# A change to a kernel

A Trainium2 kernel in raw Bass for eight cores. Each change is traced through the code before it is run; then its result is given, and at the end why.

## The inputs

From the reference program:

~~~python
D_MODEL = 1024
BATCH = 4
SEQ = 4096
DEPTH = 1
CONV_DIM = D_MODEL
CONV_GROUPS = 8
CONV_K = 3
MLSTM_HEADS = 4
MLSTM_DQK = 128
MLSTM_DV = 256
MLSTM_DIM = MLSTM_HEADS * MLSTM_DV
CHUNK = 128
D_FF = 2816
N_MOD = 6
EPS = 1e-6
IN_SIZES = (CONV_DIM, CONV_DIM, CONV_DIM,
            MLSTM_HEADS * MLSTM_DQK, MLSTM_HEADS * MLSTM_DQK,
            MLSTM_DIM, MLSTM_DIM, MLSTM_HEADS, MLSTM_HEADS,
            D_MODEL, D_MODEL)
N_IN = 3 * CONV_DIM + 2 * MLSTM_HEADS * MLSTM_DQK + 2 * MLSTM_DIM + 2 * MLSTM_HEADS + 2 * D_MODEL
F_GATE_OFFSET = 3 * CONV_DIM + 2 * MLSTM_HEADS * MLSTM_DQK + 2 * MLSTM_DIM + MLSTM_HEADS
kernel_name = "hybrid_conv_mlstm_adaln_block"
def setup_inputs(seed: int = 0) -> dict:
    key = jax.random.key(seed)
    ks = jax.random.split(key, 20)
    f32 = jnp.float32
    nrm = lambda k, shape, scale: jax.random.normal(k, shape, f32) * scale
    b_in = nrm(ks[6], (DEPTH, N_IN), 0.01)
    f_bias = jnp.linspace(3.0, 6.0, MLSTM_HEADS, dtype=f32)
    b_in = b_in.at[:, F_GATE_OFFSET:F_GATE_OFFSET + MLSTM_HEADS].add(f_bias)
    return {
        "x": nrm(ks[0], (BATCH, SEQ, D_MODEL), 1.0),
        "c": nrm(ks[1], (BATCH, D_MODEL), 1.0),
        "w_ada": nrm(ks[2], (DEPTH, D_MODEL, N_MOD * D_MODEL), 0.5 * D_MODEL ** -0.5),
        "b_ada": nrm(ks[3], (DEPTH, N_MOD * D_MODEL), 0.01),
        "g_norm_mix": 1.0 + nrm(ks[4], (DEPTH, D_MODEL), 0.05),
        "w_in": nrm(ks[5], (DEPTH, D_MODEL, N_IN), D_MODEL ** -0.5),
        "b_in": b_in,
        "conv_mix_w": nrm(ks[7], (DEPTH, CONV_K, CONV_DIM), CONV_K ** -0.5),
        "mlstm_head_g": 1.0 + nrm(ks[8], (DEPTH, MLSTM_HEADS, MLSTM_DV), 0.05),
        "w_proj_conv": nrm(ks[9], (DEPTH, CONV_DIM, D_MODEL), CONV_DIM ** -0.5),
        "w_proj_mlstm": nrm(ks[10], (DEPTH, MLSTM_DIM, D_MODEL), MLSTM_DIM ** -0.5),
        "w_out": nrm(ks[11], (DEPTH, D_MODEL, D_MODEL), D_MODEL ** -0.5),
        "g_norm_ffn": 1.0 + nrm(ks[12], (DEPTH, D_MODEL), 0.05),
        "w_up": nrm(ks[13], (DEPTH, D_MODEL, 2 * D_FF), D_MODEL ** -0.5),
        "conv_ffn_w": nrm(ks[14], (DEPTH, CONV_K, D_FF), CONV_K ** -0.5),
        "w_down": nrm(ks[15], (DEPTH, D_FF, D_MODEL), D_FF ** -0.5),
        "g_final": 1.0 + nrm(ks[16], (D_MODEL,), 0.05),
    }
~~~

## The kernel

This version passes the check below. Parts that the changes do not touch are left out, as marked.

~~~python
import numpy as np
import concourse.bass as bass
import concourse.mybir as mybir
from concourse.bass_utils import run_bass_kernel_spmd
from contextlib import ExitStack
F32 = mybir.dt.float32
BF16 = mybir.dt.bfloat16
AF = mybir.ActivationFunctionType
ALU = mybir.AluOpType
AX = mybir.AxisListType
D = 1024
DFF = 2816
# ... lines 13 to 15 left out
NFF = 22
HAL = 4
# ... lines 18 to 24 left out
PC_B, PC_ADA, PC_GMIX, PC_GFFN, PC_CW, PC_CWF, PC_GH, PC_BG, PC_FLAG, PC_C = 0, 56, 104, 112, 120, 144, 210, 218, 226, 227
NPC = 235
SH1, SH2 = 0, 24
KS = [(0, 8), (8, 8), (16, 6)]
CHUNKS = [[(C0 - HAL, HAL, 2048 - HAL)] + [(C0 + i * 128, 128, 2048 + i * 128) for i in range(8)],
# ... lines 30 to 36 stand in the diff
XSEQ = [(c * 128, PLAST if c == NPF - 1 else 128) for c in range(NPF)] + [(2048 - HAL, HAL)] + [(2048 + i * 128, 128) for i in range(8)]
XBUF = [n % 10 for n in range(NPF)] + [n % 6 for n in range(9)]
def group_of(kind, st, c):
    return next(g for g, cs in enumerate(GROUPS[kind][st]) if c in cs)
def chunks_in(st, t0, n):
    return [c for c, (a, p, _) in enumerate(CHUNKS[st]) if a < t0 + n and t0 < a + p]
def groups_in(kind, st, t0, n):
    return sorted({group_of(kind, st, c) for c in chunks_in(st, t0, n)})
def blocks_in(st, c):
    t0, p, _ = CHUNKS[st][c]
# ... lines 47 to 51 left out
def mix_orders(st):
    nb, nch = len(TBS[st]), NCH[st]
    fill, at, t = [], {}, 0.0
# ... lines 55 to 107 left out
    order = lambda v: [x for _, x in sorted(v, key=lambda e: e[0])]
    return pe, order(act), order(dve)
MIX = [mix_orders(0), mix_orders(1)]
QSEQ = [("G0", 2), ("q", 0), ("G1", 2), ("q", 1), ("G2", 2), ("q", 2), ("G3", 2), ("q", 3), ("G4", 2), ("G5", 2)]
KSEQ = [[("G0", 0), ("k", 0), ("G1", 0), ("k", 1), ("G2", 0), ("k", 2), ("G3", 0), ("k", 3), ("G4", 0), ("state", 0)],
# ... lines 113 to 128 stand in the diff
def weight_tiles():
    out = {}
    for n in (2, 3, 0, 1):
        out["ada", n] = ("w_ada", n * TW, 8, 512)
    out["k", 0] = ("w_in", IN_K, 8, 512)
    for st in range(2):
# ... lines 135 to 167 left out
WT = weight_tiles()
# ... lines 169 to 177 left out
    def up(self, fam, *key, n=1):
        self.total[fam] = self.total.get(fam, 0) + n
        self.value[(fam,) + key] = self.total[fam]
        return self.sem(fam), n
    def at(self, fam, *key):
        return self.sem(fam), (1 if self.known is None else self.known[(fam,) + key])
# ... lines 184 to 189 left out
class Banks:
    def __init__(self, known):
        self.known, self.at, self.held, self.n, self.kept = known, {}, {}, 0, set()
    def _own(self, b, name, freed):
        before = self.held.get(b)
        self.held[b] = (freed,) + name
        return [before] if before else []
    def take(self, name, freed):
        b = self.n
        while b in self.kept:
            b = (b + 1) % 8
        self.n = (b + 1) % 8
        self.at[name] = b
        return b, self._own(b, name, freed)
# ... lines 204 to 208 left out
        self.at[name] = b
# ... lines 210 to 212 left out
        self.at[name] = b
        return b, self._own(b, name, freed)
    def of(self, name):
        return 0 if self.known is None else self.known[name]
class Slots:
# ... lines 218 to 222 left out
    def before(self, n):
# ... lines 224 to 234 left out
    K = Ctx()
    K.nc = nc
    dram = lambda name, shape, kind="ExternalInput": nc.dram_tensor(name, list(shape), F32, kind=kind).ap()
    K.dr = {n: dram(n, s) for n, s in (
        ("xin", [4096, D]), ("pcol", [128, NPC]), ("bada_row", [1, 2048]), ("b_row", [1, 1536]), ("g_final", [1, D]),
        ("w_gate", [128, 64]), ("w_ada", [128, 12 * TW]), ("w_in", [128, 16 * TW]), ("w_proj_conv", [128, 2 * TW]),
        ("w_proj_mlstm", [128, 2 * TW]), ("w_out", [128, 2 * TW]), ("w_up_a", [128, 8 * DFF]), ("w_up_g", [128, 8 * DFF]),
        ("w_down", [128, 2 * 22 * 512]))}
    K.dr["y"] = dram("y", [2048, D], kind="ExternalOutput")
    with ExitStack() as es:
        K.T = Tally(nc, es, known and known["sem"])
        K.P = Banks(known and known["bank"])
        K.S = Slots(known and known["slot"])
# ... lines 248 to 254 left out
def layout(K, es):
# ... lines 256 to 258 left out
    K.identb = sb("identb", [128, 128], BF16)
    K.identf = sb("identf", [128, 128])
    K.maskf = sb("maskf", [128, 128])
    K.onesf = sb("onesf", [128, 128])
    K.onesb = sb("onesb", [128, 128], BF16)
    K.pcol = sb("pcol_t", [128, NPC])
    K.modc = sb("modc", [128, 48])
    K.G1 = sb("G1", [128, 8])
    K.G2 = sb("G2", [128, 8])
    K.bqs = sb("bqs", [128, 4])
    K.scol = sb("scol", [128, 8], BF16)
    K.scolbc = sb("scolbc", [128, 8, 128], BF16)
    K.wgate = sb("wgate", [128, 8, 8], BF16)
    K.gt1bc = sb("gt1bc", [128, D], BF16)
    K.gt2bc = sb("gt2bc", [128, D], BF16)
    K.gfinbc = sb("gfinbc", [128, D])
    K.bvbc = sb("bvbc", [128, D], BF16)
    K.C32 = sb("C32", [128, 4, 257])
    K.Cb = sb("Cb", [128, 4, 257], BF16)
    K.mcarry = sb("mcarry", [1, 4])
    K.uhalo = sb("uhalo", [128, 8, 2])
    K.ahalo = sb("ahalo", [128, NFF, 2])
    K.wslot = [sb(f"wslot{i}", [128, 8, 512], BF16) for i in range(NSLOT)]
    K.xt = [sb(f"xt{i}", [128, D])[:] for i in range(2)]
    K.xnb = [sb(f"xnb{i}", [128, D], BF16) for i in range(4)]
    K.sqj = sb("sqj", [128, D], BF16)
    K.stat = sb("stat", [128, 3 * 72])
    K.sml = [sb(f"sml{i}", [128, 12]) for i in range(2)]
    K.gmt = {n: sb("gm_" + n, [128, 64]) for n in ("abs", "e", "logf", "alpha", "b", "tmp", "wG", "sold", "dmin", "wGp")}
    K.gmr = {n: sb("gr_" + n, [1, 72]) for n in ("arow", "grow", "mb", "mp", "sold")}
    K.acol = sb("gm_acol", [128, 1])
    K.graw = sb("graw", [128, 16, 8])
    K.graws = sb("graws", [128, 9, 8])
    K.psum = es.enter_context(nc.psum_tensor("psum", [128, 8, 512], F32))
# ... lines 293 to 298 left out
    def at(region, o, shape, dt=F32):
        n = 1
        for s_ in shape[1:]:
            n *= s_
        b0 = off[region] + o
        if dt == BF16:
            v = flat[0:shape[0], b0 // 4:b0 // 4 + n // 2].bitcast(BF16)
        else:
            v = flat[0:shape[0], b0 // 4:b0 // 4 + n]
        if len(shape) == 3:
            v = v.rearrange("p (a b) -> p a b", b=shape[2])
        elif len(shape) == 4:
            v = v.rearrange("p (a b c) -> p a b c", b=shape[2], c=shape[3])
        return v
    K.hT = at("A", 0, [128, 8, NTP], BF16)
    K.sgoT = at("B", 0, [128, 8, NTP], BF16)
    K.qT = at("C", 0, [128, 4, NTP], BF16)
    K.kT = at("C", 8320, [128, 4, NTP], BF16)
    K.zT = at("C", 0, [128, 8, NTP], BF16)
    K.ktok = at("D", 0, [128, 9, 512], BF16)
    K.vaug = at("D", 9216, [128, 9, 4, 257], BF16)
    K.ycT = at("E", 0, [128, 8, NTP], BF16)
    K.x1 = at("D", 0, [128, 8, D])
    K.xt = K.xt + [at("C", i * 4096, [128, D]) for i in range(4)] + [at("A", i * 4096, [128, D]) for i in range(4)]
    K.xs = at("F", 0, [128, NTP])
    K.u = at("F", 4160, [128, NTP + 2])
    K.t3 = at("F", 8336, [128, NTP])
    K.sgf = [at("F", 0, [128, NTP]), at("F", 8336, [128, NTP])]
    K.Sm = [at("F", 12512 + i * 1024, [128, 4, 128], BF16) for i in range(2)]
    K.Xs = at("F", 14560, [128, 4, 257])
    K.sg = [at("F", i * 2080, [128, NTP], BF16) for i in range(2)]
    K.zc = [at("F", 4160 + i * 4160, [128, NTP]) for i in range(2)]
    K.badabc = at("F", 18688, [128, 512])
    K.act = ([at("B", j * 2080, [128, NTP], BF16) for j in range(8)] + [at("C", j * 2080, [128, NTP], BF16) for j in range(8)]
             + [at("F", j * 2080, [128, NTP], BF16) for j in range(6)])
    K.as_ = [at("F", 12480 + i * 4168, [128, NTP + 2]) for i in range(2)]
    K.t3f = [at("E", 16640 - 8320 + i * 4160, [128, NTP]) for i in range(2)]
    K.xnp = [at("D", i * 2048, [128, D], BF16) for i in range(13)] + [at("E", i * 2048, [128, D], BF16) for i in range(3)]
    K.kwp = at("B", 0, [128, 16, 512], BF16)
    K.hTp = [at("F", i * 8192, [128, 8, 512], BF16) for i in range(2)]
    K.MT = at("F", 0, [128, 8, 512], BF16)
    K.nsb = at("F", 16384, [128, 512])
    K.shn = [at("F", 18432 + i * 2048, [128, 512]) for i in range(2)]
    K.bkbc = at("E", 3 * 2048, [128, 512], BF16)
    def wv(key):
        _, _, kc, ncol = WT[key]
        i = K.S.place[key]
        return K.wslot[i][:].rearrange("p k n -> p (k n)")[:, 0:kc * ncol].rearrange("p (k n) -> p k n", n=ncol)
    K.wv = wv
    K.row = lambda n, c, w=1: K.gmr[n][0:1, c * 4:(c + w) * 4]
    names = ([("p", c) for c in range(NPF)] + [("f", st, i) for st in range(2) for i in range(NCH[st])]
             + [("h2", st, c) for st in range(2) for c in range(NCH[st])] + [("y", st, c) for st in range(2) for c in range(8)])
    K.stat_of = {n: i * 3 for i, n in enumerate(names)}
    seq = ([(("f", 0, i), i % 4) for i in range(9)] + [(("hm", 0, c), c % 4) for c in range(9)]
           + [(("h2", 0, c), (9 + c) % 4) for c in range(9)] + [(("f", 1, c), (18 + c) % 4) for c in range(8)]
           + [(("hm", 1, c), c % 4) for c in range(8)] + [(("h2", 1, c), (26 + c) % 4) for c in range(8)])
    K.xnb_of, K.xnb_before, held = {}, {}, {}
    for name, i in seq:
        K.xnb_of[name] = i
        K.xnb_before[name] = held.get(i)
        held[i] = name
    K.xt_of, K.xt_before, held = {}, {}, {0: ("f", 0, 6), 1: ("f", 0, 7)}
    for n, name in enumerate([("r", 0, c) for c in range(9)] + [("f", 1, c) for c in range(8)] + [("r", 1, c) for c in range(8)]):
# ... lines 362 to 367 stand in the diff
        return ("D", st, c, 1)
    return ("tr", kind, st, group_of(kind, st, c), 7)
def pe_program(K):
    pe, T, P, S, psum = K.nc.tensor, K.T, K.P, K.S, K.psum
    def freed(olds):
        for o in olds:
            ev = T.at(*o)
            if T.new("pe", ev):
                pe.wait_ge(*ev)
    def weights(key, gated=None):
        ev = T.at(f"w{S.place[key]}", *key) if gated is None else T.at("gated", *key)
# ... lines 379 to 383 left out
        b, olds = P.take(("ada", n), "dve_out")
# ... lines 385 to 389 left out
    def ada_bcast(n):
        w = weights(("ada", n))
        b, olds = P.take(("ada", n), "dve_out")
        freed(olds)
        for k in range(8):
            ins = pe.matmul(psum[:, b, :], lhsT=K.scolbc[:, k, :], rhs=w[:, k, :], start=(k == 0), stop=(k == 7))
        ins.then_inc(*T.up("psum", "ada", n))
    def ada(n):
# ... lines 398 to 407 stand in the diff
                ins = pe.matmul(psum[:, b, c:c + p], lhsT=a[0:p, k * 128:(k + 1) * 128], rhs=K.identb[0:p, 0:p], start=True, stop=True)
                c += p
# ... lines 410 to 416 stand in the diff
        t0, n = TBS[st][i]
        b, olds = P.take(name + (i,), freed_by)
        freed(olds)
        for k in range(8):
            need_h(kind, st, t0, n, k)
            ins = pe.matmul(psum[:, b, 0:n], lhsT=w[:, k, col0:col0 + 128], rhs=K.hT[:, k, t0:t0 + n], start=(k == 0), stop=(k == 7))
        ins.then_inc(*T.up("psum", *name, i))
    def unit_h(kind, name, st, key, col0, freed_by, blocks=None):
# ... lines 425 to 434 left out
        b, olds = P.take(("kp", c), "dve_out")
# ... lines 436 to 447 left out
    def stage_gates(st):
        b, olds = P.take(("gs", st), "dve_out")
        freed(olds)
        for c, (t0, p, _) in enumerate(CHUNKS[st]):
# ... lines 452 to 454 left out
        ins.then_inc(*T.up("psum", "gs", st))
# ... lines 456 to 503 left out
        b, olds = P.take(("sn",), "dve_out")
# ... lines 505 to 520 left out
    def values(st, c, half):
        t0, p, _ = CHUNKS[st][c]
        w = weights(("v", st, half))
        b, olds = P.take(("v", st, c, half), "dve_out")
# ... lines 525 to 538 left out
    def mem_K(st, c):
        t0, p, _ = CHUNKS[st][c]
        b, olds = P.take(("K", st, c), "dve_out")
# ... lines 542 to 546 left out
    def mem_A(st, c):
        t0, p, _ = CHUNKS[st][c]
        b, olds = P.take(("S", st, c), "dve_out")
# ... lines 550 to 554 left out
    def mem_X(st, c, pair):
        t0, p, _ = CHUNKS[st][c]
        xb, olds = P.take2(("X", st, c, pair), "act_out")
        freed(olds)
        for ev in (T.at("dve_out", "v", st, c, 1), T.at("dve_out", "S", st, c), T.at("Cb", st, c)):
# ... lines 560 to 568 left out
        ev = T.at("dve_out", "K", st, c)
# ... lines 570 to 576 left out
    def mem_D(st, c, half):
        t0, p, _ = CHUNKS[st][c]
        hm = K.xnb[K.xnb_of["hm", st, c]]
        b, olds = P.take(("D", st, c, half), "dve_out")
# ... lines 581 to 649 left out
    def out_proj(st):
        for kind, c in OUT_PE[st]:
# ... lines 652 to 654 left out
            t0, p, _ = CHUNKS[st][c]
# ... lines 656 to 663 left out
                            pe.wait_ge(*ev)
                    ins = pe.matmul(psum[0:p, b, :], lhsT=K.zT[:, k, t0:t0 + p], rhs=w[:, k, :], start=(k == 0), stop=(k == 7))
                ins.then_inc(*T.up("psum", "out", st, c, i))
        for i in range(2):
# ... lines 668 to 674 stand in the diff
            blocks = (range(1), range(1, nb), range(nb))[part]
            key = ("u" + kind, st, j // 4)
            unit_h("h2", key[:1] + (st, j), st, key, (j % 4) * 128, "act_out" if kind == "a" else "dve_out", blocks)
            if part > 0 and (j % 4 == 3 or j == NFF - 1):
                S.free(key, "psum", *key[:1], st, j, nb - 1)
    def down(st):
        main = [c for c in range(NCH[st]) if CHUNKS[st][c][1] == 128]
# ... lines 682 to 741 left out
def act_program(K):
    act, T, P, psum, pcol, modc = K.nc.scalar, K.T, K.P, K.psum, K.pcol, K.modc
    def col(i):
        return pcol[:, i:i + 1]
    def norm(name, src, written, p):
        s = K.stat_of[name]
# ... lines 748 to 756 stand in the diff
            act.wait_ge(*T.at("psum", "gp", g * 4 - 5))
        transp(("p", g), K.hTp[g % 2], 0, sum(XSEQ[c][1] for c in range(g * 4, g * 4 + 4)), K.G1, SH1)
    def group_cols(kind, st, g):
        cs = GROUPS[kind][st][g]
        return CHUNKS[st][cs[0]][0], sum(CHUNKS[st][c][1] for c in cs)
# ... lines 762 to 767 left out
    def evac(name, st, i, out, func, **kw):
        t0, n = TBS[st][i]
        act.activation(out=out[:, t0:t0 + n], in_=psum[:, P.of(name + (i,)), 0:n], func=func, **kw)._wait_ge(*T.at("psum", *name, i)).then_inc(*T.up("act_out", *name, i))
# ... lines 771 to 776 left out
    def gate_step(kind, st):
        ng = NGC[st] * 4
        gm, gr = K.gmt, K.gmr
        if kind == "G0":
            act.activation(out=gm["e"][:, 0:ng], in_=gm["abs"][:, 0:ng], func=AF.Exp, scale=-1.0)._wait_ge(*T.at("gate", "abs", st)).then_inc(*T.up("gate_act", "e", st))
            act.activation(out=gm["e"][:, 0:ng], in_=gm["e"][:, 0:ng], func=AF.Ln, bias=1.0)._wait_ge(*T.at("gate_act", "e", st)).then_inc(*T.up("gate_act", "ln", st))
        elif kind == "G1":
            act.activation(out=gr["grow"][:, 0:ng], in_=psum[0:1, P.of(("g1", st)), 0:ng], func=AF.Copy)._wait_ge(*T.at("psum", "g1", st)).then_inc(*T.up("act_out", "g1", st))
        elif kind == "G3":
            act.activation(out=gr["arow"][:, 0:ng], in_=psum[0:1, P.of(("g3", st)), 0:ng], func=AF.Copy)._wait_ge(*T.at("psum", "g3", st)).then_inc(*T.up("act_out", "g3", st))
        elif kind == "G4" and st < 2:
            act.activation(out=K.row("sold", 0, NGC[st]), in_=K.row("sold", 0, NGC[st]), func=AF.Exp)._wait_ge(*T.at("gate", "sold_in", st)).then_inc(*T.up("gate_act", "sold", st))
        elif kind == "G5":
# ... lines 790 to 792 left out
            act.activation(out=gm["sold"][:, 0:ng], in_=psum[:, P.of(("g5", st)), 0:ng], func=AF.Copy)._wait_ge(*T.at("psum", "g5", st)).then_inc(*T.up("act_out", "g5", st))
            act.activation(out=gm["wG"][:, 0:ng], in_=gm["tmp"][:, 0:ng], func=AF.Exp)._wait_ge(*T.at("gate", "tmp", st)).then_inc(*T.up("wG", st))
            act.activation(out=gm["dmin"][:, 0:ng], in_=gm["b"][:, 0:ng], func=AF.Exp, scale=-1.0)._wait_ge(*T.at("dve_out", "g4", st)).then_inc(*T.up("dmin", st))
    def prefix_state():
        for accs in PASSES:
            for _, fb in accs:
                if fb is None:
                    act.activation(out=K.nsb, in_=psum[:, P.of(("Mn",)), :], func=AF.Copy)._wait_ge(*T.at("psum", "Mn")).then_inc(*T.up("act_out", "Mn"))
                    act.wait_ge(*T.at("act_out", "Mn"))
# ... lines 802 to 804 left out
                act.activation(out=K.shn[fb % 2], in_=K.nsb, func=AF.Identity, scale=modc[:, SH1 + fb:SH1 + fb + 1]).then_inc(*T.up("shn", fb))
    def need(*evs):
        for ev in evs:
            if T.new("act", ev):
                act.wait_ge(*ev)
    def mem_Cb(st, c):
# ... lines 811 to 814 left out
        else:
            need(T.at("act_out", "g5", 1), T.at("psum", "X", 0, NCH[0] - 1, 1))
        for h in range(4):
            if c > 0:
                need(T.at("dve_out", "P", st, c - 1, h))
            ins = act.activation(out=K.Cb[:, h, :], in_=K.C32[:, h, :], func=AF.Identity, scale=K.gmt["sold"][:, c * 4 + h:c * 4 + h + 1])
        ins.then_inc(*T.up("Cb", st, c))
    def mem_X(st, c, pair):
        p = CHUNKS[st][c][1]
        xb = P.of(("X", st, c, pair))
        if c > 0:
            need(T.at("d4a", st, c - 1))
        act.activation(out=K.Xs[0:p, pair * 2:pair * 2 + 2, :], in_=psum[0:p, xb:xb + 2, 0:257], func=AF.Copy)._wait_ge(
            *T.at("psum", "X", st, c, pair)).then_inc(*T.up("act_out", "X", st, c, pair))
    def mem_sq(st, c):
        p = CHUNKS[st][c][1]
        sm = K.sml[c % 2]
        need(T.at("d4", st, c))
        for h in range(4):
            ins = act.activation(out=K.sqj[0:p, h * 256:(h + 1) * 256], in_=K.Xs[0:p, h, 0:256], func=AF.Square, scale=sm[0:p, h:h + 1],
                                 accum_out=sm[0:p, 4 + h:5 + h])
        ins.then_inc(*T.up("s4a", st, c))
        act.activation(out=sm[0:p, 4:8], in_=sm[0:p, 4:8], func=AF.Sqrt, scale=1.0 / 256, bias=EPS)._wait_ge(*T.at("s4a", st, c)).then_inc(*T.up("s4", st, c))
    def mem_hm(st, c):
        p = CHUNKS[st][c][1]
        sm = K.sml[c % 2]
        hm = K.xnb[K.xnb_of["hm", st, c]]
# ... lines 842 to 844 left out
        ins.then_inc(*T.up("hm", st, c))
    def mix(st):
        nb = len(TBS[st])
        for kind, *a in MIX[st][1]:
# ... lines 849 to 854 left out
            elif kind == "tap2":
# ... lines 856 to 858 left out
                act.activation(out=K.t3[:, T0S[st]:NT], in_=K.u[:, 2 + T0S[st]:NT + 2], func=AF.Identity, scale=col(PC_CW + j * 3 + 2))._wait_ge(
# ... lines 860 to 864 left out
            elif a[0] == "o":
                _, j, i = a
# ... lines 867 to 869 left out
            elif a[0] == "x":
                _, j, i = a
# ... lines 872 to 876 left out
    def merge(st):
        nb = len(TBS[st])
        for j in range(8):
# ... lines 880 to 883 left out
            for i in range(nb):
                act.wait_ge(*T.at("dve_out", "pc", st, j, i))
# ... lines 886 to 896 left out
    def up_a(st, j, blocks):
        cw = PC_CWF + j * 3
        a_s, t3 = K.as_[j % 2], K.t3f[j % 2]
        if j >= 2:
            act.wait_ge(*T.at("taps_f", st, j - 2, len(TBS[st]) - 1))
        for i in blocks:
            evac(("ua", st, j), st, i, a_s[:, 2:], AF.Copy)
        e0, e1 = TBS[st][blocks[0]][0], sum(TBS[st][blocks[-1]])
        if j >= 2:
            act.wait_ge(*T.at("dve_out", "ug", st, j - 2, len(TBS[st]) - 1))
        act.activation(out=t3[:, e0:e1], in_=a_s[:, 2 + e0:2 + e1], func=AF.Identity, scale=col(cw + 2))._wait_ge(*(T.at("a", st, j) if st == 0 and blocks[0] == 0 else T.at("act_out", "ua", st, j, blocks[-1]))).then_inc(*T.up("tapf2", st, j, blocks[-1]))
# ... lines 908 to 914 stand in the diff
                up_a(st, j, (range(1), range(1, nb), range(nb))[part])
    def down(st):
        main = [c for c in range(NCH[st]) if CHUNKS[st][c][1] == 128]
        for i in range(2):
            for n, c in enumerate(main):
# ... lines 920 to 940 left out
    act.wait_ge(*T.at("xn", "p", 9))
# ... lines 942 to 947 left out
    act.wait_ge(*T.at("xn", "f", 0, 8))
# ... lines 949 to 969 left out
def dve_program(K):
    dve, T, P, psum, pcol, modc = K.nc.vector, K.T, K.P, K.psum, K.pcol, K.modc
# ... lines 972 to 978 left out
    def ada_cols(n):
        dve.tensor_tensor(out=modc[:, n * 4:n * 4 + 4], in0=psum[:, P.of(("ada", n)), 0:4], in1=pcol[:, PC_ADA + n * 4:PC_ADA + n * 4 + 4],
                          op=ALU.add)._wait_ge(*T.at("psum", "ada", n)).then_inc(*T.up("dve_out", "ada", n))
    def ada_bcast(n):
        dst, half = (K.gt1bc, n - 4) if n < 6 else (K.gt2bc, n - 10)
        dve.wait_ge(*T.at("bada", n))
        dve.tensor_tensor(out=dst[:, half * 512:(half + 1) * 512], in0=psum[:, P.of(("ada", n)), :], in1=K.badabc, op=ALU.add)._wait_ge(*T.at("psum", "ada", n)).then_inc(
# ... lines 986 to 988 left out
    def gain(n, behind):
        dst, sc0, g0 = ((K.G1, 8, PC_GMIX), (K.G2, 32, PC_GFFN))[n - 1]
        dve.scalar_tensor_tensor(out=dst[:], in0=modc[:, sc0:sc0 + 8], scalar=1.0, in1=pcol[:, g0:g0 + 8], op0=ALU.add, op1=ALU.mult)._wait_ge(*T.at("dve_out", "ada", behind)).then_inc(
# ... lines 992 to 997 left out
    def norm(name, src, dst, p, behind=None):
# ... lines 999 to 1001 left out
        dve.tensor_scalar(out=dst, in0=src, scalar1=rs, scalar2=None, op0=ALU.mult).then_inc(*T.up("xn", *name))
    def norm_xnb(name, src, p):
        before = K.xnb_before[name]
        norm(name, src, K.xnb[K.xnb_of[name]][0:p, :], p, T.at("psum", *read_by_pe(before)) if before else None)
    def norm_x(n):
        p = XSEQ[n][1]
        src = K.xt[XBUF[n]][0:p, :]
        if n < NPF:
            norm(("p", n), src, K.xnp[n][0:p, :], p)
# ... lines 1011 to 1019 stand in the diff
            dve.wait_ge(*T.at("psum", "gp", g * 4 - 5))
        transp(("p", g), K.hTp[g % 2], 0, sum(XSEQ[c][1] for c in range(g * 4, g * 4 + 4)), K.G1, SH1)
    def group_cols(kind, st, g):
        cs = GROUPS[kind][st][g]
        return CHUNKS[st][cs[0]][0], sum(CHUNKS[st][c][1] for c in cs)
# ... lines 1025 to 1030 left out
    def prefix_keys(c):
        p = XSEQ[c][1]
        dve.tensor_tensor(out=K.kwp[0:p, c, :], in0=psum[0:p, P.of(("kp", c)), :], in1=K.bkbc[0:p, :], op=ALU.add)._wait_ge(*T.at("psum", "kp", c)).then_inc(*T.up("dve_out", "kp", c))
# ... lines 1034 to 1036 left out
    def stage_gates(st):
        b = P.of(("gs", st))
        dve.wait_ge(*T.at("psum", "gs", st))
# ... lines 1040 to 1043 left out
        gate_evac(K.graws, b, c0, NCH[st], 128).then_inc(*T.up("dve_out", "gs", st))
    def gate_step(kind, st):
# ... lines 1046 to 1054 left out
        if kind == "G0":
            dve.scalar_tensor_tensor(out=v("abs"), in0=fg, scalar=-1.0, in1=fg, op0=ALU.mult, op1=ALU.max)._wait_ge(*(T.at("dve_out", "gp") if st == 2 else T.at("dve_out", "gs", st))).then_inc(*T.up("gate", "abs", st))
# ... lines 1057 to 1064 left out
        elif kind == "G2":
            dve.tensor_reduce(out=K.acol[0:ng, :], in_=psum[0:ng, P.of(("g2", st)), 0:128], axis=AX.X, op=ALU.max)._wait_ge(*T.at("psum", "g2", st)).then_inc(*T.up("gate", "g2", st))
        elif kind == "G4" and st == 2:
            dve.wait_ge(*T.at("act_out", "g3", st))
# ... lines 1069 to 1077 left out
        elif kind == "G4":
            dve.wait_ge(*T.at("act_out", "g3", st))
# ... lines 1080 to 1090 left out
            if st == 0:
                dve.tensor_scalar(out=row("sold", 1), in0=row("sold", 1), scalar1=pcol[0:1, PC_FLAG:PC_FLAG + 1], scalar2=None, op0=ALU.mult).then_inc(
# ... lines 1093 to 1130 left out
    def need(*evs):
        for ev in evs:
            if T.new("dve", ev):
                dve.wait_ge(*ev)
# ... lines 1135 to 1172 left out
    def mem_D(st, c, half):
        t0, p, _ = CHUNKS[st][c]
# ... lines 1175 to 1178 left out
    def mix(st):
        nb, t0_ = len(TBS[st]), T0S[st]
        for kind, *a in MIX[st][2]:
# ... lines 1182 to 1185 left out
            elif kind == "sgo":
                j, = a
                dve.tensor_scalar(out=K.sgoT[:, j, t0_:NT], in0=K.sgf[j % 2][:, t0_:NT], scalar1=col(PC_GH + j), scalar2=None, op0=ALU.mult)._wait_ge(
                    *T.at("act_out", "o", st, j, nb - 1)).then_inc(*T.up("sgo", st, j))
# ... lines 1190 to 1195 left out
            elif kind == "u_out":
                j, = a
                if st == 0:
                    dve.tensor_scalar(out=K.u[:, 2 + t0_:2 + t0_ + HAL], in0=K.u[:, 2 + t0_:2 + t0_ + HAL], scalar1=flag, scalar2=None, op0=ALU.mult)._wait_ge(
                        *T.at("dve_out", "c", st, j, 0)).then_inc(*T.up("u_flag", j))
                dve.tensor_copy(out=K.uhalo[:, j, :], in_=K.u[:, NT:NT + 2])._wait_ge(*T.at("dve_out", "c", st, j, nb - 1)).then_inc(*T.up("uh", st, j))
            elif kind == "taps":
# ... lines 1203 to 1205 left out
                dve.scalar_tensor_tensor(out=K.t3[:, t0_:NT], in0=K.u[:, 1 + t0_:NT + 1], scalar=col(cw + 1), in1=K.t3[:, t0_:NT], op0=ALU.mult, op1=ALU.add)._wait_ge(
                    *T.at("tap2", st, j)).then_inc(*T.up("tap1", st, j))
                dve.scalar_tensor_tensor(out=K.t3[:, t0_:NT], in0=K.u[:, t0_:NT], scalar=col(cw), in1=K.t3[:, t0_:NT], op0=ALU.mult, op1=ALU.add)._wait_ge(
# ... lines 1209 to 1224 left out
            elif a[0] == "c":
                _, j, i = a
                t0, n = TBS[st][i]
                need(T.at("act_out", "x", st, j, i))
                dve.scalar_tensor_tensor(out=K.u[:, 2 + t0:2 + t0 + n], in0=psum[:, P.of(("c", st, j, i)), 0:n], scalar=col(PC_B + 16 + j),
                                         in1=K.xs[:, t0:t0 + n], op0=ALU.add, op1=ALU.mult)._wait_ge(*T.at("psum", "c", st, j, i)).then_inc(
                    *T.up("dve_out", "c", st, j, i))
            elif a[0] == "b":
                _, j, i = a
                t0, n = TBS[st][i]
                need(T.at("taps", st, j))
                dve.scalar_tensor_tensor(out=K.ycT[:, j, t0:t0 + n], in0=psum[:, P.of(("b", st, j, i)), 0:n], scalar=col(PC_B + 8 + j),
                                         in1=K.t3[:, t0:t0 + n], op0=ALU.add, op1=ALU.mult)._wait_ge(*T.at("psum", "b", st, j, i)).then_inc(
                    *T.up("dve_out", "b", st, j, i))
    def gate_out(st, i):
        key = ("out", st, i)
        w = K.wv(key)
        need(T.at("dve_out", "ada", 4 + i))
        dve.tensor_tensor(out=w, in0=w, in1=K.gt1bc[:, i * 512:(i + 1) * 512].rearrange("p (o n) -> p o n", o=1).to_broadcast([128, 8, 512]),
                          op=ALU.mult)._wait_ge(*T.at(f"w{K.S.place[key]}", *key)).then_inc(*T.up("gated", *key))
    def gate_down(st, i, s):
# ... lines 1246 to 1248 left out
        dve.tensor_tensor(out=w, in0=w, in1=K.gt2bc[:, i * 512:(i + 1) * 512].rearrange("p (o n) -> p o n", o=1).to_broadcast([128, KS[s][1], 512]),
                          op=ALU.mult)._wait_ge(*T.at(f"w{K.S.place[key]}", *key)).then_inc(*T.up("gated", *key))
    def merge(st):
        for j in range(8):
            sg, zc = K.sg[j % 2], K.zc[j % 2]
            for i, (t0, n) in enumerate(TBS[st]):
                dve.wait_ge(*T.at("act_out", "gc", st, j, i))
                dve.tensor_tensor(out=zc[:, t0:t0 + n], in0=psum[:, P.of(("pc", st, j, i)), 0:n], in1=sg[:, t0:t0 + n], op=ALU.mult)._wait_ge(*T.at("psum", "pc", st, j, i)).then_inc(
                    *T.up("dve_out", "pc", st, j, i))
            if st == 0 and (j, 0) in ADA_MERGE:
                ada(ADA_MERGE[j, 0])
            for i, (t0, n) in enumerate(TBS[st]):
                dve.wait_ge(*T.at("act_out", "gm", st, j, i))
                dve.tensor_tensor(out=sg[:, t0:t0 + n], in0=psum[:, P.of(("pm", st, j, i)), 0:n], in1=sg[:, t0:t0 + n], op=ALU.mult)._wait_ge(*T.at("psum", "pm", st, j, i)).then_inc(
                    *T.up("dve_out", "pm", st, j, i))
# ... lines 1264 to 1271 stand in the diff
        return K.x1[:, c - 1 if st == 0 else c, :]
    def out_proj(st):
        for kind, c in OUT_DVE[st]:
            if kind == "tr":
                h2_group(st, c)
                continue
            if kind == "xn":
                norm_xnb(("h2", st, c), x1_of(st, c), CHUNKS[st][c][1])
                continue
            p = CHUNKS[st][c][1]
            xi = K.xt_of["r", st, c]
            dst = x1_of(st, c)
            for i in range(2):
                need(T.at(f"x{xi}", "r", st, c))
                dve.tensor_tensor(out=dst[:, i * 512:(i + 1) * 512], in0=psum[0:p, P.of(("out", st, c, i)), :], in1=K.xt[xi][0:p, i * 512:(i + 1) * 512],
                                  op=ALU.add)._wait_ge(*T.at("psum", "out", st, c, i)).then_inc(*T.up("dve_out", "out", st, c, i))
    def up_a(st, j, blocks):
        nb, t0_ = len(TBS[st]), T0S[st]
        cw = PC_CWF + j * 3
        a_s, t3 = K.as_[j % 2], K.t3f[j % 2]
        e0, e1 = TBS[st][blocks[0]][0], sum(TBS[st][blocks[-1]])
        if blocks[0] == 0:
            dve.tensor_copy(out=a_s[:, t0_:t0_ + 2], in_=K.ahalo[:, j, :])._wait_ge(*(T.at("ah0") if st == 0 else T.at("ah", 0, j))).then_inc(*T.up("a_in", st, j))
            dve.wait_ge(*T.at("a_in", st, j))
        dve.wait_ge(*T.at("act_out", "ua", st, j, blocks[-1]))
        if st == 0 and blocks[0] == 0:
            dve.tensor_scalar(out=a_s[:, 2 + t0_:2 + t0_ + HAL], in0=a_s[:, 2 + t0_:2 + t0_ + HAL], scalar1=flag, scalar2=None, op0=ALU.mult).then_inc(
# ... lines 1299 to 1302 left out
        dve.scalar_tensor_tensor(out=t3[:, e0:e1], in0=a_s[:, 1 + e0:1 + e1], scalar=col(cw + 1), in1=t3[:, e0:e1], op0=ALU.mult, op1=ALU.add)._wait_ge(*T.at("tapf2", st, j, blocks[-1])).then_inc(
            *T.up("tapf1", st, j, blocks[-1]))
        dve.scalar_tensor_tensor(out=t3[:, e0:e1], in0=a_s[:, e0:e1], scalar=col(cw), in1=t3[:, e0:e1], op0=ALU.mult, op1=ALU.add)._wait_ge(*T.at("tapf1", st, j, blocks[-1])).then_inc(
            *T.up("taps_f", st, j, blocks[-1]))
    def up_g(st, j, blocks):
        nb = len(TBS[st])
        t3 = K.t3f[j % 2]
        for i in blocks:
            t0, n = TBS[st][i]
            need(T.at("silu", st, j, 0 if j < 2 and i == 0 else nb - 1))
            dve.tensor_tensor(out=K.act[j][:, t0:t0 + n], in0=psum[:, P.of(("ug", st, j, i)), 0:n], in1=t3[:, t0:t0 + n], op=ALU.mult)._wait_ge(
# ... lines 1314 to 1320 stand in the diff
            blocks = (range(1), range(1, nb), range(nb))[part]
            if kind == "a":
                up_a(st, j, blocks)
            else:
                up_g(st, j, blocks)
                if j in GATE_AT:
                    gate_down(st, 0, GATE_AT[j])
    def down(st):
        main = [c for c in range(NCH[st]) if CHUNKS[st][c][1] == 128]
        for i in range(2):
            for n, c in enumerate(main):
                ci = c - (1 - st)
                xv = K.x1[:, ci, :]
                dve.tensor_tensor(out=xv[:, i * 512:(i + 1) * 512], in0=psum[:, P.of(("dn", st, i, c)), :], in1=xv[:, i * 512:(i + 1) * 512], op=ALU.add)._wait_ge(*T.at("psum", "dn", st, i, c)).then_inc(
                    *T.up("dve_out", "dn", st, i, c))
                if i == 1:
# ... lines 1337 to 1340 left out
                    dve.scalar_tensor_tensor(out=xv, in0=xv, scalar=rs, in1=K.gfinbc[:], op0=ALU.mult, op1=ALU.mult).then_inc(*T.up("y", st, ci))
# ... lines 1342 to 1357 left out
    dve.tensor_scalar(out=K.bqs[:], in0=pcol[:, PC_B + 24:PC_B + 28], scalar1=QS, scalar2=None, op0=ALU.mult)._wait_ge(*T.at("pcol")).then_inc(*T.up("bqs"))
# ... lines 1359 to 1410 left out
def pool_program(K):
    pool, T, S, dr = K.nc.gpsimd, K.T, K.S, K.dr
    hold = {5: ("x", "p", 13), 6: ("x", "f", 8)}
    def weights(n):
# ... lines 1415 to 1417 left out
        if S.before(n) is not None:
            pool.wait_ge(*T.at(*S.before(n)))
        pool.dma_start(out=K.wslot[i][:].rearrange("p k n -> p (k n)")[:, 0:kc * ncol], in_=dr[name][:, t:t + kc * ncol], max_dma_last_dim=8192).then_inc(
            *T.up(f"w{i}", *key, n=16))
    pool.dma_start(out=K.wgate[:].rearrange("p k n -> p (k n)"), in_=dr["w_gate"]).then_inc(*T.up("wgate", n=16))
    for n in range(5):
        weights(n)
    pool.dma_start(out=K.bkbc, in_=dr["b_row"][:, 0:512].partition_broadcast(128)).then_inc(*T.up("bk", n=16))
# ... lines 1426 to 1433 left out
    pool.dma_start(out=K.bvbc[:], in_=dr["b_row"][:, 512:1536].partition_broadcast(128)).then_inc(*T.up("bv", n=16))
# ... lines 1435 to 1440 left out
def sp_program(K):
    sp, T, dr = K.nc.sync, K.T, K.dr
    def ask_x(n):
        row0, p = XSEQ[n]
        i = XBUF[n]
        name = ("p", n) if n < NPF else ("f", 0, n - NPF)
        sp.dma_start(out=K.xt[i][0:p, :], in_=dr["xin"][row0:row0 + p, :]).then_inc(*T.up(f"x{i}", *name, n=16))
    def load_row(kind, st, c):
        name = (kind, st, c)
        _, p, row0 = CHUNKS[st][c]
        i = K.xt_of[name]
        before = K.xt_before[name]
        if before[0] == "r":
            halo = CHUNKS[before[1]][before[2]][1] < 128
            sp.wait_ge(*(T.at("xn", "h2", before[1], before[2]) if halo else T.at("dve_out", "out", before[1], before[2], 1)))
        else:
            sp.wait_ge(*T.at("xn", *before))
        sp.dma_start(out=K.xt[i][0:p, :], in_=dr["xin"][row0:row0 + p, :]).then_inc(*T.up(f"x{i}", *name, n=16))
    def bada(n, before):
        row0 = (n - 4 if n < 6 else n - 10) * 512 + (0 if n < 6 else 1024)
        if before is None:
            sp.wait_ge(*T.at("dve_out", "M", 7))
        else:
            sp.wait_ge(*T.at("dve_out", "ada", before))
        sp.dma_start(out=K.badabc, in_=dr["bada_row"][:, row0:row0 + 512].partition_broadcast(128)).then_inc(*T.up("bada", n, n=16))
    def store(st, ci):
        r = st * 1024 + ci * 128
        sp.wait_ge(*T.at("y", st, ci))
        sp.dma_start(out=dr["y"][r:r + 128, :], in_=K.x1[:, ci, :]).then_inc(*T.up(f"y{st * 8 + ci}", st, ci, n=16))
    sp.dma_start(out=K.pcol[:], in_=dr["pcol"]).then_inc(*T.up("pcol", n=16))
    for n in range(4):
        ask_x(n)
    sp.wait_ge(*T.at(f"w{K.S.place['ada', 0]}", "ada", 0))
    for n in range(4, 10):
        ask_x(n)
    for n in range(10, NPF + 9):
        prev = n - 10 if n < NPF else (n - 6)
        sp.wait_ge(*(T.at("xn", "p", prev) if prev < NPF else T.at("xn", "f", 0, prev - NPF)))
        ask_x(n)
    sp.dma_start(out=K.gfinbc[:], in_=dr["g_final"].partition_broadcast(128)).then_inc(*T.up("gfin", n=16))
    for st in range(2):
        if st == 0:
            for n, before in ((4, None), (5, 4), (10, 5), (11, 10)):
                bada(n, before)
        for c in range(NCH[st]):
            load_row("r", st, c)
        if st == 0:
            for c in range(8):
                load_row("f", 1, c)
        for ci in range(8):
            store(st, ci)
    for st in range(2):
        for ci in range(8):
            sp.wait_ge(*T.at(f"y{st * 8 + ci}", st, ci))
def _col(v, nchunk):
    return np.asarray(v, np.float32).reshape(nchunk, 128).T
# ... lines 1497 to 1500 left out
def make_in_maps(x, c, w_ada, b_ada, g_norm_mix, w_in, b_in, conv_mix_w, mlstm_head_g, w_proj_conv, w_proj_mlstm,
# ... lines 1502 to 1534 left out
    for core in range(8):
        bi, hf = core // 2, core % 2
        xin = x[bi] if hf == 1 else np.concatenate([x[bi, 0:2048], x[bi, 0:2048]], axis=0)
# ... lines 1538 to 1557 left out
~~~

## The check

Each version is built for the chip and then run in the instruction-level simulator with its race detector on. The run must end, and the outputs must be finite and agree with the reference within bounds. A version can fail by a data race, a semaphore race, a deadlock, NaN or inf, wrong values, a read of memory that it has not written, or a refusal by the build. The simulator fills memory that was never written with NaN and refuses most reads of bytes that still belong to an earlier tile.

## Change 1, to the kernel above

~~~diff
--- before.py
+++ after.py
@@ -30,7 +30,7 @@
           [(C0 + i * 128, 128, 3072 + i * 128) for i in range(8)]]
 TBS = [[(C0 - HAL, 512), (C0 - HAL + 512, 258), (C0 - HAL + 770, 258)], [(C0, 512), (C0 + 512, 512)]]
 GROUPS = {"f": [[[0, 1, 2], [3, 4, 5], [6, 7, 8]], [[0, 1, 2, 3], [4, 5, 6, 7]]],
-          "h2": [[[0, 1, 2], [3, 4], [5, 6], [7, 8]], [[0, 1], [2, 3], [4, 5], [6, 7]]]}
+          "h2": [[[0, 1], [2, 3], [4, 5], [6, 7], [8]], [[0, 1], [2, 3], [4, 5], [6, 7]]]}
 NCH = [9, 8]
 T0S = [C0 - HAL, C0]
 NT = C0 + 1024
@@ -113,16 +113,16 @@
         [("G0", 1), ("q", 0), ("G1", 1), ("q", 1), ("G2", 1), ("q", 2), ("G3", 1), ("q", 3), ("G4", 1), ("k", 0), ("k", 1), ("k", 2), ("k", 3)]]
 NGC = {0: 9, 1: 8, 2: NPF}
 PASSES = [[(0, None), (1, 0), (2, 1), (3, 2), (4, 3)], [(5, 4), (6, 5), (7, 6), (0, 7)]]
-OUT_PE = [[("out", 0), ("out", 1), ("out", 2), ("out", 3), ("out", 4), ("tr", 0), ("out", 5), ("out", 6), ("tr", 1), ("out", 7), ("out", 8), ("tr", 2)],
+OUT_PE = [[("out", 0), ("out", 1), ("out", 2), ("out", 3), ("tr", 0), ("out", 4), ("out", 5), ("tr", 1), ("out", 6), ("out", 7), ("tr", 2), ("out", 8)],
           [("out", 0), ("out", 1), ("out", 2), ("out", 3), ("tr", 0), ("out", 4), ("out", 5), ("tr", 1), ("out", 6), ("out", 7), ("tr", 2)]]
-OUT_ACT = [[("sq", 0), ("sq", 1), ("sq", 2), ("sq", 3), ("sq", 4), ("tr", 0), ("sq", 5), ("sq", 6), ("tr", 1), ("sq", 7), ("sq", 8), ("tr", 2)],
+OUT_ACT = [[("sq", 0), ("sq", 1), ("sq", 2), ("sq", 3), ("tr", 0), ("sq", 4), ("sq", 5), ("tr", 1), ("sq", 6), ("sq", 7), ("tr", 2), ("sq", 8)],
            [("sq", 0), ("sq", 1), ("sq", 2), ("sq", 3), ("tr", 0), ("sq", 4), ("sq", 5), ("tr", 1), ("sq", 6), ("sq", 7), ("tr", 2)]]
-OUT_DVE = [[("out", 0), ("xn", 0), ("out", 1), ("out", 2), ("xn", 1), ("out", 3), ("xn", 2), ("out", 4), ("xn", 3), ("tr", 0), ("out", 5), ("xn", 4),
-            ("out", 6), ("xn", 5), ("tr", 1), ("out", 7), ("xn", 6), ("out", 8), ("xn", 7), ("tr", 2), ("xn", 8)],
+OUT_DVE = [[("out", 0), ("xn", 0), ("out", 1), ("out", 2), ("xn", 1), ("out", 3), ("xn", 2), ("tr", 0), ("out", 4), ("xn", 3), ("out", 5), ("xn", 4),
+            ("tr", 1), ("out", 6), ("xn", 5), ("out", 7), ("xn", 6), ("tr", 2), ("out", 8), ("xn", 7), ("xn", 8)],
            [("out", 0), ("out", 1), ("xn", 0), ("out", 2), ("xn", 1), ("out", 3), ("xn", 2), ("tr", 0), ("out", 4), ("xn", 3), ("out", 5), ("xn", 4),
             ("tr", 1), ("out", 6), ("xn", 5), ("out", 7), ("xn", 6), ("tr", 2), ("xn", 7)]]
-UPSEQ = ([("a", 0, 0), ("a", 1, 0), ("g", 0, 0), ("tr", 3, 0), ("g", 1, 0), ("a", 0, 1), ("a", 1, 1), ("g", 0, 1), ("a", 2, 2), ("g", 1, 1)]
-         + [u for j in range(3, NFF) for u in (("a", j, 2), ("g", j - 1, 2))] + [("g", NFF - 1, 2)])
+UPSEQ = [[("tr", g, 0) for g in gs[:-1]] + [("a", 0, 0), ("a", 1, 0), ("tr", gs[-1], 0), ("g", 0, 0), ("g", 1, 0), ("a", 0, 1), ("a", 1, 1), ("g", 0, 1), ("a", 2, 2), ("g", 1, 1)]
+         + [u for j in range(3, NFF) for u in (("a", j, 2), ("g", j - 1, 2))] + [("g", NFF - 1, 2)] for gs in ((3, 4), (3,))]
 GATE_AT = {17: 0, 19: 1, 21: 2}
 GATE_DN = {2: 0, 3: 1, 5: 2}
 FRONT_DN = {(0, 4): 0, (1, 0): 1}
@@ -362,6 +362,8 @@
         K.xt_of[name] = n % 2
         K.xt_before[name] = held.get(n % 2)
         held[n % 2] = name
+def tr_by(kind, k):
+    return ("act_out", "dve_out")[k // 2 % 2 if kind == "h2" else k % 2]
 def read_by_pe(name):
     kind, st, c = name
     if kind == "hm":
@@ -398,10 +400,12 @@
         (ada_bcast if n in (4, 5, 10, 11) else ada_cols)(n)
         S.free(("ada", n), "psum", "ada", n)
     def transp(tag, tiles):
+        two = tag[0] == "h2"
         for k in range(8):
-            b, olds = P.take(("tr",) + tag + (k,), "act_out" if k % 2 == 0 else "dve_out")
-            freed(olds)
-            c = 0
+            c = 256 if two and k % 2 else 0
+            if c == 0:
+                b, olds = P.take(("tr",) + tag + (k + 1 if two else k,), tr_by(tag[0], k))
+                freed(olds)
             for a, ev, p in tiles:
                 if T.new("pe", ev):
                     pe.wait_ge(*ev)
@@ -410,7 +414,7 @@
             ins.then_inc(*T.up("psum", "tr", *tag, k))
     def need_h(kind, st, t0, n, k):
         for g in groups_in(kind, st, t0, n):
-            ev = T.at("act_out" if k % 2 == 0 else "dve_out", "tr", kind, st, g, k)
+            ev = T.at(tr_by(kind, k), "tr", kind, st, g, k)
             if T.new("pe", ev):
                 pe.wait_ge(*ev)
     def proj_h(kind, name, st, w, col0, i, freed_by):
@@ -668,7 +672,7 @@
             S.free(("out", st, i), "psum", "out", st, NCH[st] - 1, i)
     def up(st):
         nb = len(TBS[st])
-        for kind, j, part in UPSEQ:
+        for kind, j, part in UPSEQ[st]:
             if kind == "tr":
                 h2_group(st, j)
                 continue
@@ -748,9 +752,12 @@
         act.activation(out=K.sqj[0:p, :], in_=src, func=AF.Square, accum_out=K.stat[0:p, s:s + 1])._wait_ge(*written).then_inc(*T.up("ssq", *name))
         act.activation(out=K.stat[0:p, s + 1:s + 2], in_=K.stat[0:p, s:s + 1], func=AF.Sqrt, scale=1.0 / D, bias=EPS)._wait_ge(*T.at("ssq", *name)).then_inc(*T.up("sd", *name))
     def transp(tag, dst, col0, n, G, sh0):
-        for k in range(0, 8, 2):
-            b = P.of(("tr",) + tag + (k,))
-            act.activation(out=dst[:, k, col0:col0 + n], in_=psum[:, b, 0:n], func=AF.Identity, bias=modc[:, sh0 + k:sh0 + k + 1],
+        two = tag[0] == "h2"
+        for k in range(8):
+            if tr_by(tag[0], k) != "act_out":
+                continue
+            b, c = P.of(("tr",) + tag + (k // 2 * 2 + 1 if two else k,)), 256 if two and k % 2 else 0
+            act.activation(out=dst[:, k, col0:col0 + n], in_=psum[:, b, c:c + n], func=AF.Identity, bias=modc[:, sh0 + k:sh0 + k + 1],
                            scale=G[:, k:k + 1])._wait_ge(*T.at("psum", "tr", *tag, k)).then_inc(*T.up("act_out", "tr", *tag, k))
     def prefix_group(g):
         if g >= 2:
@@ -908,7 +915,7 @@
         act.activation(out=t3[:, e0:e1], in_=t3[:, e0:e1], func=AF.Silu)._wait_ge(*T.at("taps_f", st, j, blocks[-1])).then_inc(*T.up("silu", st, j, blocks[-1]))
     def up(st):
         nb = len(TBS[st])
-        for kind, j, part in UPSEQ:
+        for kind, j, part in UPSEQ[st]:
             if kind == "tr":
                 h2_group(st, j)
             elif kind == "a":
@@ -1011,9 +1018,12 @@
         else:
             norm_xnb(("f", 0, n - NPF), src, p)
     def transp(tag, dst, col0, n, G, sh0):
-        for k in range(1, 8, 2):
-            b = P.of(("tr",) + tag + (k,))
-            dve.tensor_scalar(out=dst[:, k, col0:col0 + n], in0=psum[:, b, 0:n], scalar1=G[:, k:k + 1], scalar2=modc[:, sh0 + k:sh0 + k + 1],
+        two = tag[0] == "h2"
+        for k in range(8):
+            if tr_by(tag[0], k) != "dve_out":
+                continue
+            b, c = P.of(("tr",) + tag + (k // 2 * 2 + 1 if two else k,)), 256 if two and k % 2 else 0
+            dve.tensor_scalar(out=dst[:, k, col0:col0 + n], in0=psum[:, b, c:c + n], scalar1=G[:, k:k + 1], scalar2=modc[:, sh0 + k:sh0 + k + 1],
                               op0=ALU.mult, op1=ALU.add)._wait_ge(*T.at("psum", "tr", *tag, k)).then_inc(*T.up("dve_out", "tr", *tag, k))
     def prefix_group(g):
         if g >= 2:
@@ -1264,8 +1274,8 @@
                 dve.tensor_tensor(out=K.zT[:, j, t0:t0 + n], in0=sg[:, t0:t0 + n], in1=zc[:, t0:t0 + n], op=ALU.add)._wait_ge(*T.at("dve_out", "pm", st, j, i)).then_inc(*T.up("z", st, j, i))
             if st == 0 and (j, 1) in ADA_MERGE:
                 ada(ADA_MERGE[j, 1])
-            if j in (6, 7):
-                gate_out(st, j - 6)
+            if j in (5, 6):
+                gate_out(st, j - 5)
     def x1_of(st, c):
         if CHUNKS[st][c][1] < 128:
             return K.xt[K.xt_of["r", st, c]][0:HAL, :]
@@ -1314,7 +1324,7 @@
                 *T.at("psum", "ug", st, j, i)).then_inc(*T.up("dve_out", "ug", st, j, i))
     def up(st):
         nb = len(TBS[st])
-        for kind, j, part in UPSEQ:
+        for kind, j, part in UPSEQ[st]:
             if kind == "tr":
                 h2_group(st, j)
                 continue
~~~

### Trace

1. Hunks, in order.
 - `GROUPS["h2"][0]`: four groups become five; hT column ranges and the `tr` events of stage 0.
 - `OUT_PE/OUT_ACT/OUT_DVE[0]`: order of out, sq, xn and tr in stage 0. `UPSEQ` becomes one list per stage.
 - `tr_by`: which engine evacuates transpose k; semaphores act_out and dve_out.
 - `transp` on PE: for h2, k even at columns 0.. and k odd at columns 256.. of one PSUM bank, one `P.take` per pair.
 - `need_h`: the semaphore chosen by `tr_by`.
 - `transp` on ACT and DVE: bank name and column base.
 - `gate_out` moved from j = 6, 7 to j = 5, 6.
 - `UPSEQ[st]` in three programs.

2. Shapes. Chunk 0 of stage 0 has 4 rows, the others 128. Group widths are 4+128 = 132, then 256, 256, 256, 128; in stage 1 four times 256. Do two transposes fit in one bank? The largest pair covers 0:256 and 256:512, which is 512 fp32 = 2 KiB. The old three-chunk group of 260 columns would not fit, and that is what the regrouping removes. The shapes fit.

3. Bank names. PE for k = 0 takes `("tr","h2",st,g,1)` with freed-by `tr_by("h2",0)` = act_out. For k = 1, `c` is 256, nothing is taken and `b` keeps its value. k = 2, 3 use name 3 with dve_out; k = 4, 5 name 5 with act_out; k = 6, 7 name 7 with dve_out. The readers use `k // 2 * 2 + 1`, giving 1,1,3,3,5,5,7,7. The names agree. For tags p and f, `two` is false and the names and engines are as before.

4. Does the release of a pair's bank wait for both readers? The next owner waits on `T.at("act_out","tr","h2",st,g,1)`. ACT handles k = 0 and then k = 1 in its FIFO, both counted on act_out, so the value for k = 1 covers both reads. Release to a later owner is ordered.

5. Accumulation bits. Each transpose matmul has `start=True, stop=True`, so the k = 1 matmuls clear the bits of the whole bank, including the columns of k = 0. The Trainium skill's PSUM page states that clearing touches the bits and not the data, and nothing here accumulates later. Values are kept.

6. Accesses inside one pair. PE runs, for k = 0, the matmuls into `psum[:, b, c:c + p]` at 0:128 and 128:256, and the last carries `ins.then_inc(*T.up("psum", "tr", *tag, k))`. That line sits inside the k loop, so k = 0 has its own increment. PE then goes to k = 1 in the same `b`, columns 256:512. What does PE wait for there? `freed(olds)` is now under `if c == 0:`, hence skipped. `if T.new("pe", ev)` concerns the xn tiles, already waited for at k = 0. So PE waits for nothing from ACT.
 ACT for k = 0 reads `psum[:, b, c:c + n]` with c = 0 after `_wait_ge(*T.at("psum", "tr", *tag, k))`, k = 0. That wait opens when the first half is done, exactly as PE begins writing the second half. Nothing orders ACT's read of columns 0:256 against PE's write of 256:512 in the same bank and the same 128 partitions.

7. Is that harmless because the columns are disjoint? The same PSUM page says that a TensorE write and a ScalarE or VectorE access to one bank and quadrant at once is `PSUM_COLLISION`, also at disjoint columns, and that the guard must go by bank and quadrant. All quadrants are shared here. So the suspicion does not close: k = 0 against k = 1 on ACT, k = 2 against k = 3 on DVE, likewise 4/5 and 6/7, in every h2 group of both stages.

8. Can overlap be avoided by timing? PE follows k = 0 at once with two 128-column matmuls; the ACT read covers 256 columns and starts when its semaphore rises. If ACT is idle, they are likely to coincide; if ACT is late, they may not. No wait forces the order, so the conflict exists. Before the change each k had its own bank, taken and freed with its own reader, so this pairing is new.

9. Two readers in one bank: `tr_by` puts k = 0 and 1 both on ACT and k = 2 and 3 both on DVE, so ACT and DVE never read the same h2 bank. That side is closed by `k // 2 % 2`.

10. Consumers. `need_h` calls `tr_by(kind, k)`, so k = 1 of h2 is awaited on act_out and k = 2 on dve_out, matching the producers. Stage 0 block 0 spans C0-4 to C0+508, chunks 0 to 4, groups 0, 1, 2, all transposed in out_proj. Block 1 (to C0+766) needs groups 2 and 3; block 2 needs 3 and 4. In `UPSEQ[0]`, `("tr",3,0)` and `("tr",4,0)` stand before `("a",0,1)`. In stage 1 block 1 needs groups 2 and 3, and tr 3 stands before `("a",0,1)`. Covered.

11. Deadlock in the new orders? In stage 0, PE tr 0 needs xn 0 and 1, which DVE issues before its tr 0. PE tr 1 needs xn 2 and 3; DVE has xn 3 after out 4, and PE issues out 4 before tr 1. PE tr 2 needs xn 5, placed by DVE after out 6, and PE has out 6 earlier. ACT sq 4 after tr 0 precedes DVE's xn 4. xnb has four buffers: xn 4 waits for PE tr 0, xn 6 for tr 1, xn 8 for tr 2, each before it in the orders. tr 3 needs xn 7, after DVE's out 8, and PE issued out 8 first. No cycle in these.

12. `gate_out` one step earlier. DVE at j = 5 waits for the load of ("out", st, 0) and for ada 4, and at j = 6 for ("out", st, 1) and ada 5. For stage 0 this needs ada 5 to be placed no later than j = 6, and the slot order in `weight_tiles`, `NSLOT` and `Slots` to release the slot without PE's j = 7. Those lines are left out, so a deadlock there is neither shown nor excluded.

13. Operands: ACT and DVE read fp32 PSUM at byte 1024 of a bank and write bf16 hT in SBUF; scale, bias and scalars are [128,1] columns as before. Legal.

14. Weighing. Names, columns, release and orders hold. The one printed fault is step 6: the first half of a bank is handed to its reader while PE still writes the second half. It is met at h2 group 0 of stage 0, k = 0/1, provided the `gate_out` move does not stop the run earlier. The forecast is a PSUM bank conflict between PE and the evacuating engine; the remaining doubt is whether disjoint columns in one bank are reported.

Verdict before the run: it fails with a data race (chance of passing: 27 in 100).

### Result

The version failed with a data race.

~~~text
PsumBankConflict: PSUM bank conflict (core 0): DVE READ(psum) and the earlier PE WRITE(psum) both use PSUM bank 3, partitions 0-31, and nothing orders them: the earlier instruction is PE instruction #3203 and engine DVE is only synchronized with PE instructions through #3201.
Prior Instruction I-3786 :  PE Matmult out=[dt.float32@psum_set+1796:[[4096, 128], [1, 128]]] in=[dt.bfloat16@identb_set:[[128, 128], [1, 128]], dt.bfloat16@xnb2_set+384:[[1024, 128], [1, 128]]] start_tensor_calc=True stop_tensor_calc=True tile_size=(128, 128) tile_position=(0, 0)  update:S[s_psum]++1
Current Instruction I-10926 : DVE TensorScalarPtr wait:S[s_psum]>=461 out=[dt.bfloat16@arena_set+2092:[[58416, 128], [1, 132]]] in=[dt.float32@psum_set+1536:[[4096, 128], [1, 132]], dt.float32@G2_set+2:[[8, 128], [1, 1]], dt.float32@modc_set+26:[[48, 128], [1, 1]]] op0=AluOpType.mult reverse0=False op1=AluOpType.add reverse1=False apply_transpose=False is_tensor_scalar_addr=False is_scalar_tensor_tensor=False is_tensor_tensor_scan=False negate_second_output=False  update:S[s_dve_out]++1
~~~

## Trying a fix

Step 6, in its DVE form: the read at 1536 with `modc` 26 is k = 2 in bank 3 (group 0, 132 columns); the write at 1796 from `xnb2` 384 is k = 3. DVE knows PE through #3201, not #3203. Both readers of a pair must await the odd increment.

~~~diff
--- before.py
+++ after.py
@@ -759,5 +759,5 @@
             b, c = P.of(("tr",) + tag + (k // 2 * 2 + 1 if two else k,)), 256 if two and k % 2 else 0
             act.activation(out=dst[:, k, col0:col0 + n], in_=psum[:, b, c:c + n], func=AF.Identity, bias=modc[:, sh0 + k:sh0 + k + 1],
-                           scale=G[:, k:k + 1])._wait_ge(*T.at("psum", "tr", *tag, k)).then_inc(*T.up("act_out", "tr", *tag, k))
+                           scale=G[:, k:k + 1])._wait_ge(*T.at("psum", "tr", *tag, k // 2 * 2 + 1 if two else k)).then_inc(*T.up("act_out", "tr", *tag, k))
     def prefix_group(g):
         if g >= 2:
@@ -1025,5 +1025,5 @@
             b, c = P.of(("tr",) + tag + (k // 2 * 2 + 1 if two else k,)), 256 if two and k % 2 else 0
             dve.tensor_scalar(out=dst[:, k, col0:col0 + n], in0=psum[:, b, c:c + n], scalar1=G[:, k:k + 1], scalar2=modc[:, sh0 + k:sh0 + k + 1],
-                              op0=ALU.mult, op1=ALU.add)._wait_ge(*T.at("psum", "tr", *tag, k)).then_inc(*T.up("dve_out", "tr", *tag, k))
+                              op0=ALU.mult, op1=ALU.add)._wait_ge(*T.at("psum", "tr", *tag, k // 2 * 2 + 1 if two else k)).then_inc(*T.up("dve_out", "tr", *tag, k))
     def prefix_group(g):
         if g >= 2:
~~~

With both reads of a pair behind the odd k, PE has finished the bank, and its next owner already waits for the odd read. PE waits for no reader between the halves, so no cycle arises; counts and space are unchanged. The failing run had reached stage 0's out projection, past its `gate_out` move. Stage 1's weight slots and the later order in `UPSEQ` remain unproved, a modest risk. Chance of passing: 88 in 100.

The patched version failed with a data race.

~~~text
RaceCondition: Single-core race (core 0)
WRITE(arena) without proper synchronization with prior op READ(arena) which is Activation instruction #619, but this WRITE is only synchronized with Activation instructions through #618.
Prior Instruction I-9718 : ACT Activation out=[dt.bfloat16@xnb1_set:[[1024, 128], [1, 256]]] in=[dt.float32@arena_set+27216:[[29208, 128], [1, 256]], 0, dt.float32@sml1_set+8:[[12, 128], [1, 1]], 0] func=ActivationFunctionType.Identity 
Current Instruction I-9726 : ACT Activation wait:S[s_psum]>=740 out=[dt.float32@arena_set+27216:[[29208, 128], [1, 514]]] in=[dt.float32@psum_set+2048:[[4096, 128], [512, 2], [1, 257]], 0, 1, 0] func=ActivationFunctionType.Copy  update:S[s_act_out]++1
~~~

### A second try, on top of the first

The first fault is gone: the run got past it and shows another that it hid. 27216 is `K.Xs`, since 29208 words less the 22528 bytes of region F, plus 14560, is word 27216. The prior read, #619, is head 0 of `mem_hm` for an odd chunk (`sml1`, column 8); the write is `mem_X` pair 0 of the next chunk, from banks 4 and 5. ACT waits there for `d4a` and psum 740, which reach only #618; no printed wait names `hm`. The change cut stage 0's h2 takes from 32 to 20, rotating later banks, so an old owner whose ACT event had covered the read likely fell away. `mem_X` must wait for `hm` of the preceding chunk; placed there, it covers all heads and both pairs.

~~~diff
--- before.py
+++ after.py
@@ -831,5 +831,5 @@
         xb = P.of(("X", st, c, pair))
         if c > 0:
-            need(T.at("d4a", st, c - 1))
+            need(T.at("d4a", st, c - 1), T.at("hm", st, c - 1))
         act.activation(out=K.Xs[0:p, pair * 2:pair * 2 + 2, :], in_=psum[0:p, xb:xb + 2, 0:257], func=AF.Copy)._wait_ge(
             *T.at("psum", "X", st, c, pair)).then_inc(*T.up("act_out", "X", st, c, pair))
~~~

The last head of `mem_hm` raises `hm`, so all four reads of `K.Xs` precede the overwrite, however banks fall. The event is ACT's own and must already stand earlier in its order, since the next chunk replaces the data; a deadlock is therefore unlikely. The remaining risk is another ordering that rested on the old bank rotation, in left-out lines of the mix or of later stage 1 work. Chance of passing: 77 in 100.

The patched version passed the check.

The pass confirms both waits together on the simulator; the patched version was not run on a chip. It cures both faults and keeps the whole change. The even read no longer overlaps the write of its pair's odd half, and ACT cannot start the overwrite of `K.Xs` before `hm` is complete. That rotated banks removed an earlier covering wait was a guess at left-out lines, and no run tested it. The second report shows a missing order between two ACT instructions; it does not show that the read returned overwritten data. No other place to mend shows in the printed lines.

## Why change 1 failed

The rule, from the Trainium skill's PSUM page and the first message, is that guarding goes by bank and quadrant, not by address. Before the change each k had its own bank, so a reader never shared one with the next transpose's write. The page measures engine pairs colliding even at disjoint columns, with wrong reads and status 1004, so a chip is harmed whenever the two overlap.

The second fault's rule is that an engine may overwrite a single buffer only behind a wait or an explicit drain that covers all its reads, even the engine's own. A wait for another event protects those reads only if it happens to be ordered after them. Waiting for `hm` of the preceding chunk states that order directly.

The trace in hindsight. Steps 6 and 7 decided the first fault.

Step 8, "the ACT read covers 256 columns", and "two 128-column matmuls": at group 0, which step 14 names, the read covers 132 columns and the matmuls 4 and 128. Step 6's "0:128 and 128:256" is likewise 0:4 and 4:132 there.

Step 14, "k = 0/1": the reported pair is k = 2/3 on DVE. The code left ACT's k = 0/1 equally unordered, but no report shows it. "The one printed fault is step 6" left out the overwrite of `K.Xs`, which no step follows: `mem_X` prints no wait for `hm`, though the read itself stands in left-out lines of `mem_hm`.

The result settles that disjoint columns are reported. Step 12 rested on left-out lines; the patched version keeps the `gate_out` move and passed, so the move causes no deadlock in it.

To carry over. When two transposes are packed into one PSUM bank, check that the reader of the first half waits for the last PE write to the bank and quadrants it reads, not only for the write of its own columns, or that PE waits for that read before it writes the second half. When a change alters the number of bank takes, check also that for every reused buffer some wait, its own or one ordered after all its reads, still stands before the overwrite.
